# A change to a kernel

A Trainium2 kernel in raw Bass. Each change is traced through the code before it is run; then its result is given, and at the end why.

## The inputs

From the reference program:

~~~python
D_MODEL = 1024
BATCH = 1
SEQ = 2048
DEPTH = 1
CONV_WIDTH = D_MODEL // 2
CONV_KERNEL = 31
SSM_WIDTH = D_MODEL // 2
SSM_GROUP = 16
SSM_GROUPS = SSM_WIDTH // SSM_GROUP
SSM_STATE = 64
FFN_HIDDEN = ((8 * D_MODEL + 3 * 256 - 1) // (3 * 256)) * 256
IN_COLS = 2 * CONV_WIDTH + SSM_WIDTH + 2 * D_MODEL
N_MOD = 6
EPS = 1e-6
DT_MIN = 1e-3
DT_MAX = 1e-1
kernel_name = "hybrid_conv_s5_gated_block"
_drawn_inputs = setup_inputs
def setup_inputs(seed: int = 0) -> dict:
    key = jax.random.key(seed)
    ks = jax.random.split(key, 32)
    f32 = jnp.float32
    L, D, G, P, H = DEPTH, D_MODEL, SSM_GROUPS, SSM_STATE, SSM_GROUP
    def nrm(k, shape, fan_in):
        return jax.random.normal(k, shape, f32) * fan_in ** -0.5
    def gain(k, shape):
        return 1.0 + 0.05 * jax.random.normal(k, shape, f32)
    n_idx = jnp.arange(P, dtype=f32)
    a_re = -0.5 + 0.01 * jax.random.normal(ks[8], (L, G, P), f32)
    a_im = math.pi * n_idx[None, None, :] + 0.01 * jax.random.normal(ks[9], (L, G, P), f32)
    log_dt = jax.random.uniform(ks[10], (L, G), f32, math.log(DT_MIN), math.log(DT_MAX))
    return {
        "x": jax.random.normal(ks[0], (BATCH, SEQ, D), f32),
        "c": jax.random.normal(ks[1], (BATCH, D), f32),
        "w_ada": nrm(ks[2], (L, D, N_MOD * D), D) * 0.5,
        "b_ada": 0.02 * jax.random.normal(ks[3], (L, N_MOD * D), f32),
        "norm1_g": gain(ks[4], (L, D)),
        "w_in": nrm(ks[5], (L, D, IN_COLS), D),
        "conv_w": nrm(ks[6], (L, CONV_KERNEL, CONV_WIDTH), CONV_KERNEL),
        "conv_b": 0.02 * jax.random.normal(ks[7], (L, CONV_WIDTH), f32),
        "conv_ln_g": gain(ks[11], (L, CONV_WIDTH)),
        "conv_ln_b": 0.02 * jax.random.normal(ks[12], (L, CONV_WIDTH), f32),
        "conv_proj": nrm(ks[13], (L, CONV_WIDTH, D), CONV_WIDTH),
        "ssm_a_re": a_re,
        "ssm_a_im": a_im,
        "ssm_b_re": nrm(ks[14], (L, G, P, H), 2 * H),
        "ssm_b_im": nrm(ks[15], (L, G, P, H), 2 * H),
        "ssm_c_re": nrm(ks[16], (L, G, H, P), P),
        "ssm_c_im": nrm(ks[17], (L, G, H, P), P),
        "ssm_d": jax.random.normal(ks[18], (L, SSM_WIDTH), f32),
        "ssm_log_dt": log_dt,
        "ssm_glu": nrm(ks[19], (L, SSM_WIDTH, 2 * D), SSM_WIDTH),
        "w_out": nrm(ks[20], (L, D, D), D),
        "norm2_g": gain(ks[21], (L, D)),
        "w_ffn_in": nrm(ks[22], (L, D, 2 * FFN_HIDDEN), D),
        "w_ffn_out": nrm(ks[23], (L, FFN_HIDDEN, D), FFN_HIDDEN),
        "final_g": gain(ks[24], (D,)),
    }
def setup_inputs(seed=0):
    import zlib
    import numpy as np
    out = dict(_drawn_inputs(seed))
    spreads = {}
    factors = {'b_ada': 3.234,
     'norm1_g': 8.0,
     'conv_b': 8.0,
     'conv_ln_g': 8.0,
     'conv_ln_b': 25.82,
     'ssm_a_re': 64.0,
     'ssm_a_im': 64.0,
     'ssm_b_re': 64.0,
     'ssm_b_im': 64.0,
     'ssm_c_re': 64.0,
     'ssm_c_im': 64.0,
     'ssm_log_dt': 64.0,
     'norm2_g': 3.82}
    for name, (base, spread) in spreads.items():
        noise = np.random.default_rng([zlib.crc32(name.encode()), seed]).standard_normal(out[name].shape)
        drawn = base * np.exp(spread * noise) if base else spread * noise
        out[name] = __import__('jax').numpy.asarray(drawn.astype(out[name].dtype))
    for name, factor in factors.items():
        out[name] = (out[name] * factor).astype(out[name].dtype)
    return out
~~~

## The kernel

This version passes the check below. Parts that the changes do not touch are left out, as marked.

~~~python
from contextlib import ExitStack
import numpy as np
import concourse.bass as bass
from concourse import mybir
ALU = mybir.AluOpType
ACT = mybir.ActivationFunctionType
F32 = mybir.dt.float32
F32R = mybir.dt.float32r
BF16 = mybir.dt.bfloat16
I32 = mybir.dt.int32
P = 128
EPS = 1e-6
class Steps:
    def __init__(self, sem, stages):
        self.sem, self.at, self.names, self.next = sem, {}, dict(stages), {}
# ... lines 16 to 22 left out
    def step(self, stage, name):
        want = self.names[stage][self.next[stage]]
        assert want == name, f"{stage}: {name} where {want} stands"
        self.next[stage] += 1
        return self.sem, 1
    def after(self, stage, name):
        return self.sem, self.at[stage, name]
# ... lines 30 to 32 left out
def build(nc, x, c, w_ada, b_ada, norm1_g, w_in, conv_w, conv_b, conv_ln_g, conv_ln_b, conv_proj,
          ssm_a_re, ssm_a_im, ssm_b_re, ssm_b_im, ssm_c_re, ssm_c_im, ssm_d, ssm_log_dt, ssm_glu,
          w_out, norm2_g, w_ffn_in, w_ffn_out, final_g, out):
    SEQ, D = x.shape[1], x.shape[2]
    TAPS, CW = conv_w.shape[1], conv_w.shape[2]
    G, NST, HG = ssm_b_re.shape[1:]
    FF = w_ffn_out.shape[1]
    SW = G * HG
    TB = 512
    NB = SEQ // TB
    TT = TB // P
    KD = D // P
    KC = CW // P
    KS = SW // P
    KF = FF // P
    T = P // HG
    NC = TB // T
# ... lines 50 to 53 left out
    CH = 1024
    HALF = D // 2
    ADA = 8
    SLABS = [(k, h, r) for h in range(2) for r in range(2) for k in range(2)]
    RAW, SPL = 3, 2
# ... lines 59 to 67 left out
    WEIGHT_CHUNKS = [("in", o_gl + i * P) for i in range(2 * KD)]
# ... lines 69 to 72 left out
    WEIGHT_CHUNKS = [first + WEIGHT_CHUNKS for first in FIRST_CHUNKS]
    NW = len(WEIGHT_CHUNKS[0])
# ... lines 75 to 79 left out
    for part in range(NB):
# ... lines 81 to 90 left out
    NG = SEQ // (2 * TB)
# ... lines 92 to 99 left out
    KH2 = KF // 2
    NP = 7 * NG
    N2 = NP * KH2
    OW, HR = 4, 7
# ... lines 104 to 108 left out
    K_PARTS = [(k, min(k + 3, KF // 2)) for k in range(0, KF // 2, 3)]
# ... lines 110 to 126 left out
    with ExitStack() as ctx:
# ... lines 128 to 138 left out
        raw = [place(f"raw{s}", [P, CH]) for s in range(RAW)]
        w_hi = [place(f"w_hi{s}", [P, CH], F32R) for s in range(SPL)]
# ... lines 141 to 170 left out
        mag_k = place("mag_k", [P, G, NC + 1])
# ... lines 172 to 204 left out
        mag_t = place("mag_t", [P, G])
# ... lines 206 to 240 left out
        x3 = [[place(f"x3_{half}{i}", [P, D], at=x3_at[4 * half + i]) for i in range(TT)] for half in R2]
        fgb = place("fgb", [P, D], at=dt_at)
# ... lines 243 to 254 left out
        vm, = early(ync_at, mc_at, ("vm", [P, G, T + 1, HG]))
        ktmp, = early(wst_at, spare_at, ("ktmp", [P, G, NC + 1]))
        wm, = early(ms_at, end_kept, ("wm", [P, G, T, HG]))
        sv, jexp, jer, jei, b1, ptmp, modrow, zc, dvec, ddiag, zt, one_row, turns = early(
            mc_at, ms_at, ("sv", [P, 12, G]), ("jexp", [P, T + 1, G]), ("jer", [P, T + 1, G]),
            ("jei", [P, T + 1, G]), ("b1", [P, G, HG]), ("ptmp", [P, G, HG]), ("modrow", [4, HALF]),
            ("zc", [P, KD, 7]), ("dvec", [HG, G]), ("ddiag", [HG, G, HG]), ("zt", [P, P]),
            ("one_row", [P, 7]), ("turns", [P, 2]))
        kst, = early(ms_at, end_kept, ("kst", [HG, G, T, HG]))
        ada = [place(f"ada{s}", [P, KD // 2, HALF], at=a) for s, a in enumerate(
# ... lines 265 to 270 left out
        def sem(name):
            return ctx.enter_context(nc.semaphore(name))
        R = range
# ... lines 274 to 278 left out
        GY, GE = [9] + [8] * (NB - 1), [13] * NB
        pair = lambda p: (2 * p, 2 * p + 1)
        gl = lambda lo, hi: [f"gl{i}" for i in R(lo, hi)]
        TURN = [[0, 1, 2], [3, 4, 5], [6, 7], []]
        MADE = ["g1", "sh2", "sc2", "g2"]
        by_row = lambda b: MADE[b][0] == "g"
        ad = lambda b: ["ad0", "ad1"] if by_row(b) else ["ad0"]
        def pe_steps(b):
            ssm_in_ = lambda *ms: [f"us{m}" for m in ms]
            conv_in = lambda *ms: [f"u{a}{m}" for m in ms for a in "ag"]
            quarters = [f"S{q}" for q in R(NQ)]
            if b == 0:
                names = ssm_in_(*R(KS)) + conv_in(0) + ["ct0", "ct1"] + [f"wt{n}" for n in R(8)] + conv_in(1, 2)
# ... lines 292 to 305 left out
                    names += [f"h{k}" for k in TURN[j]] if f == 0 else []
            return names
        pe_pro = ["v1", "ada1", "v0", "ada3", "ada5", "ada6", "ada7", "sums", "mt"] + h_steps[0:4] + ["bx"] + h_steps[4:] + ["v2"]
        pe_mix = [pe_steps(b) for b in R(NB)]
# ... lines 310 to 316 stand in the diff
            names += gl(0, GY[b])
            for q in R(NQ):
                names += [f"Y{q}", f"gl{GY[b] + q}"]
            names += gl(GY[b] + NQ, GE[b]) + [f"{a}{m}" for m in R(KS) for a in ("gh", "ge")] + gl(GE[b], 2 * KD)
# ... lines 321 to 324 left out
            return names + [f"mh{m}" for m in R(KD)] + h_act
        act_pro = ["cs", "dt"] + norm_act + [f"nx{i}" for i in R(TT)] + ["ej", "m8", "sj", "cj"] + h_act
        scal = Steps(sem("scalar_done"), [("pro", act_pro)] + [(b, act_steps(b)) for b in R(NB)])
# ... lines 328 to 334 stand in the diff
            if b == 0:
                names = ["u0", "u1", "u2"] + taps(CONV[b][0]) + ["u3"] + taps(CONV[b][1]) + ["in"]
            else:
                names = ["u0"] + taps(CONV[b][0]) + ["u1"] + taps(CONV[b][1]) + ["u2", "in"]
# ... lines 339 to 343 left out
            names += ["dc1", "dc2", "dc3"] + taps(CONV[b][2])
            ysl = [f"ysl{m}" for m in R(KS)]
            names += (ysl + taps(CONV[b][3]) + ["halo"] if b == 0 else ["halo"] + ysl) + ["s11", "s12", "s13"]
# ... lines 347 to 357 left out
        vec = Steps(sem("vector_done"), [("pro", ["nms", "nr"] + h_dve)] + [(b, dve_steps(b)) for b in R(NB)])
# ... lines 359 to 364 left out
        for n in R(8):
            FIXED[f"wt{n}"], FIXED[f"kk{n}"] = (6, 2, 3)[n % 3], 6 + n % 2
        for i in R(TT):
            FIXED[f"o1{i}"] = 4 + i
        for st, names in [("pro", pe_pro)] + list(enumerate(pe_mix)):
# ... lines 370 to 384 left out
        def reader(stage, n):
            if n[:2] in ("us", "gl", "zb", "ug", "wt", "kk", "ad") or n[0] in "SY":
# ... lines 387 to 390 left out
                                     "za": "mt" + n[2:], "o0": "ob" + n[1:], "o1": "ob" + n[1:]}[n[:2]])
        def bank_free(stage, n):
            use = uses[plan[stage, n]]
            j = use.index((stage, n))
            return reader(*use[j - 1]) if j else None
        raw_in = [sem(f"raw_in{s}") for s in R(RAW)]
        hi_done = sem("hi_done")
        split_done = sem("split_done")
        ssm_in = [sem(f"ssm_in{s}") for s in R(SSM)]
        turned_in = [sem(f"turned_in{q}") for q in R(NQ)]
        carry_in = sem("carry_in")
        xs_in = sem("xs_in")
        uz_out, u8_in, y_out, yz_in = ([sem(f"{n}{m}") for m in R(KS)] for n in ("uz_out", "u8_in", "y_out", "yz_in"))
# ... lines 404 to 424 left out
        outs = Steps(sem("outs_done"), [(g, i4("W") + i4("C11 sum", "C11 gated", "C11 rows") + i4("U2", "U3")
                                         + i4("U4", "C22 sum", "C22 gated", "C22 rows")
                                         + i4("C12 sum", "C12 gated", "C12 rows", "U3 gated", "U3 rows")
                                         + i4("C21 rows")) for g in R(NG)])
        x3_in = [sem(f"x3_in{n}") for n in R(2)]
        final_act, final_dve = sem("final_act"), sem("final_dve")
        half_scaled_g, half_rows = sem("half_scaled_g"), sem("half_rows")
        ENDS = [(0, 2), (2, TT)]
        end_act = Steps(sem("end_act_done"), [(n, [f"stat{i}" for i in R(*e)] + ["root"] + [f"right{i}" for i in R(*e)])
                                              for n, e in enumerate(ENDS)])
        end_dve = Steps(sem("end_dve_done"), [(n, ["mean", "over"] + [f"row{i}" for i in R(*e)])
                                              for n, e in enumerate(ENDS)])
# ... lines 437 to 450 left out
        def step_done(n):
            p, k = divmod(n, KH2)
            return (KH2 + 3) * p + (k + 1 if k < KH2 - 1 else KH2 + 3)
# ... lines 454 to 477 left out
        chunk_used = []
        for b, names in enumerate(pe_mix):
            chunk_used.append([tensor.after(b, n) for n in names if n[:2] in ("us", "gl", "ua", "ug", "oc")
                               or n in ("o03", "o13") or (n[:2] in ("cp", "za", "zb") and int(n[2]) % 2)])
# ... lines 482 to 485 left out
        def _(dve):
            v = nc.vector
            def link(ins, name=None):
                mark["n"] = mark.get("n", 0) + 1
                ins.then_inc(pro_v, 1)
                dve.wait_ge(pro_v, mark["n"])
                if name:
                    mark[name] = mark["n"]
# ... lines 494 to 515 left out
            def low(lo, src, hi, stage, step):
                v.tensor_tensor(lo, src, hi.bitcast(F32), ALU.subtract).then_inc(*vec.step(stage, step))
# ... lines 518 to 540 left out
            dve.wait_ge(*tensor.after("pro", "v1"))
# ... lines 542 to 561 left out
            dve.wait_ge(*tensor.after("pro", "v0"))
# ... lines 563 to 567 left out
            link(v.tensor_tensor(jexp[:], iota_f[:, 0:T + 1].unsqueeze(2).broadcast_to([P, T + 1, G]),
                                 lg.unsqueeze(1).broadcast_to([P, T + 1, G]), ALU.mult))
            link(v.tensor_tensor(th, dt, ai, ALU.mult))
            reduce_angle(th, th, t0)
            angles(jarg[:, 0, :, :], jarg[:, 1, :, :], jtmp[:], th, T + 1, "jargs")
            dve.wait_ge(*tensor.after("pro", "sums"))
            link(v.tensor_copy(modrow[:], bank[7][0:4, :]), "modrow")
            dve.wait_ge(*tensor.after("pro", "mt"))
# ... lines 576 to 605 left out
            def by_h(a):
                return a.unsqueeze(2).broadcast_to([P, G, HG])
            grouped = lambda i: bank[i][:].rearrange("p (g h) -> p g h", h=HG)
            first, second, part = grouped(4), grouped(5), grouped(6)
            dve.wait_ge(*tensor.after("pro", "bx"))
            link(v.tensor_tensor(b1[:], first, by_h(qr), ALU.mult))
            link(v.tensor_tensor(ptmp[:], first, by_h(qi), ALU.mult))
# ... lines 613 to 615 left out
            link(v.tensor_copy(bank[4][:], flat2(b1)))
            link(v.tensor_tensor(second, second, by_h(qr), ALU.mult))
            link(v.scalar_tensor_tensor(out=bank[5][:], in0=bank[5][:], scalar=sign[:, 0:1], in1=flat2(ptmp),
# ... lines 619 to 627 stand in the diff
            reduce_angle(ph, ph, t0)
            wide = lambda a: a[:].rearrange("p a b -> p (a b)")
            link(v.tensor_tensor(sin_t[:], iota_f[:].unsqueeze(1).broadcast_to([P, G, NC + 1]),
                                 ph.unsqueeze(2).broadcast_to([P, G, NC + 1]), ALU.mult), "angles")
            def reduce_turns():
                dve.wait_ge(*scal.after(0, "kt"))
# ... lines 634 to 636 left out
                link(v.tensor_scalar(wide(sin_t), wide(sin_t), PI_, -PI_, ALU.min, ALU.max), "kargs")
            def gated(b, m):
                dve.wait_ge(*scal.after(b, f"ug{m}"))
# ... lines 640 to 645 stand in the diff
            def skip_term():
                link(v.tensor_tensor(ddiag[:], ident[0:HG, 0:HG].unsqueeze(1).broadcast_to([HG, G, HG]),
                                     dvec[:].unsqueeze(2).broadcast_to([HG, G, HG]), ALU.mult))
# ... lines 649 to 654 left out
            for j in R(6):
                output_matrix(j)
            gated(0, 1)
# ... lines 658 to 665 stand in the diff
                             "T3": ("T2", ALU.subtract, "B11"), "B22": ("T2", ALU.add, "T1"),
                             "T4": ("B21", ALU.subtract, "T2")}[name]
                if name == "T1" and g == 0:
                    dve.wait_ge(stage_done, 4)
                    dve.wait_ge(*scal.after(NB - 1, f"h{KH - 1}"))
# ... lines 671 to 676 left out
                if name == "T3":
                    dve.wait_ge(xsum_done, xsum_count(g, "T2"))
                    if g == 0:
                        wait_self(NB - 1, f"hl{KH - 1}")
                if name == "B22":
                    dve.wait_ge(xlo_done, xcount(g, "T1"))
                if name == "T4":
                    dve.wait_ge(xlo_done, xcount(g, "B21")) if g else wait_self(NB - 1, f"hl{KD - 1}")
# ... lines 685 to 689 left out
            def mixers(b, last=False):
                def conv(part):
                    for t, m in CONV[b][part]:
# ... lines 693 to 705 left out
                def quarter(a, q, lo, hi_):
                    return a[:, q * GQ:(q + 1) * GQ, lo:hi_]
                def table(t, q, lo, hi_):
                    return t[:, q * GQ:(q + 1) * GQ, lo:hi_]
# ... lines 710 to 745 left out
                v.tensor_copy(carry[:], wst[:, :, NC]).then_inc(*vec.step(b, "last"))
# ... lines 747 to 760 left out
                v.tensor_tensor(carry[:], carry[:], cos_t[:, :, NC], ALU.mult).then_inc(*vec.step(b, "dc2"))
                wait_self(b, "dc2")
                v.tensor_tensor(carry[:], carry[:], ctmp[:], ALU.subtract).then_inc(*vec.step(b, "dc3"))
                if b == 0:
                    dve.wait_ge(mat_out, 16 * (1 + T))
# ... lines 766 to 877 left out
            def t_sum(k, name):
# ... lines 879 to 882 left out
                if name == "T1":
                    dve.wait_ge(wsrc_in, 32 * (k + 1))
                    dve.wait_ge(tw_out, 16 * k) if k else dve.wait_ge(xlo_done, xcount(NG - 1, "T4"))
# ... lines 886 to 890 left out
                if name == "T4":
                    dve.wait_ge(*scal.after(NB - 1, "ad1"))
# ... lines 893 to 983 left out
            def combine(p, i):
# ... lines 985 to 987 left out
                def step(dst, x1, x2, op, name, after=None):
                    if after:
                        dve.wait_ge(*outs.after(g, f"{after}{i}"))
                    v.tensor_tensor(dst, x1, x2, op).then_inc(*outs.step(g, f"{name}{i}"))
                def rows_of(quarter_name, half, f, src, first):
                    cols = slice(f * HALF, (f + 1) * HALF)
                    if first:
                        step(src, src, g2b[:, cols], ALU.mult, f"{quarter_name} gated", f"{quarter_name} sum")
                    row = x3[half][i][:, cols]
# ... lines 997 to 1021 left out
                elif name == "M4":
                    row = x3[1][i][:, 0:HALF]
                    step(row, row, prod, ALU.add, "C21 rows", "U3 rows")
            def final_over(g, half):
                blk = 2 * g + half
                dve.wait_ge(final_act, 5 * blk + TT)
                v.tensor_scalar(ss[:], ss[:], 1.0 / D, EPS, ALU.mult, ALU.add).then_inc(final_dve, 1)
                dve.wait_ge(final_act, 5 * blk + TT + 1)
                v.reciprocal(rs[:], sd[:]).then_inc(final_dve, 1)
            def final_row(g, half, i):
# ... lines 1032 to 1034 left out
                row = x3[half][i][:]
                v.scalar_tensor_tensor(out=row, in0=row, scalar=rs[:, i:i + 1], in1=fgb[:],
                                       op0=ALU.mult, op1=ALU.mult).then_inc(final_dve, 1)
            def end_rows(n):
                lo_, hi_ = ENDS[n]
                part = slice(lo_, hi_)
                dve.wait_ge(*end_act.after(n, f"stat{hi_ - 1}"))
# ... lines 1042 to 1049 stand in the diff
                    row = x3[1][i][:, 0:HALF]
                    v.scalar_tensor_tensor(out=row, in0=row, scalar=rs[:, i:i + 1], in1=fgb[:, 0:HALF],
                                           op0=ALU.mult, op1=ALU.mult).then_inc(*end_dve.step(n, f"row{i}"))
            for n in R(N2):
                p, k = divmod(n, KH2)
                if n + 2 < N2:
# ... lines 1056 to 1064 left out
            final_over(NG - 1, 0)
# ... lines 1066 to 1068 left out
            for n, (lo_, hi_) in enumerate(ENDS):
                for i in R(lo_, hi_):
                    combine(NP - 1, i)
                end_rows(n)
        @block.scalar
        def _(act):
# ... lines 1075 to 1078 left out
            for n, (row, src) in enumerate(((6 * KD, c[0]), (0, b_ada[0]), (7 * KD, norm1_g[0]), (8 * KD, norm2_g[0]),
# ... lines 1080 to 1108 left out
            for n, src in enumerate((ssm_a_re[0], ssm_a_im[0])):
                for half in R(2):
                    act.dma_start(nat_a[n * G:(n + 1) * G, half * NST:(half + 1) * NST], src).then_inc(poles_in, 16)
# ... lines 1112 to 1122 left out
            for i in R(TT):
                s.activation(xs[:, i, :], xs[:, i, :], ACT.Copy, scale=rs[:, i:i + 1]).then_inc(*scal.step("pro", f"nx{i}"))
            act.wait_ge(pro_v, mark["jargs"])
            s.activation(jexp[:], jexp[:], ACT.Exp).then_inc(*scal.step("pro", "ej"))
            s.activation(mag_t[:], sv[:, 4, :], ACT.Exp, scale=float(T)).then_inc(*scal.step("pro", "m8"))
# ... lines 1128 to 1131 left out
                h_tile("pro", k, 0)
            def state_matrix():
                for n in R(8):
                    act.wait_ge(*tensor.after(0, f"wt{n}"))
                    s.activation(wm[:, 4 * n:4 * n + 4, :, :].rearrange("p g s h -> p (g s h)"),
                                 bank[plan[0, f"wt{n}"]][:], ACT.Copy).then_inc(*scal.step(0, f"wt{n}"))
# ... lines 1138 to 1143 stand in the diff
                    .then_inc(*scal.step(0, "kr"))
                act.wait_ge(*scal.after(0, "kr"))
                s.activation(ktmp[:], ktmp[:], ACT.Identity, bias=turns[:, 1:2]).then_inc(*scal.step(0, "kt"))
# ... lines 1147 to 1152 left out
            def kernel_tiles():
                act.wait_ge(pro_v, mark["vm"])
                act.dma_start(vk_d[:, :, 0, :], vm[:, :, 1:, :].rearrange("p g s h -> p g (s h)")).then_inc(mat_out, 16)
                act.wait_ge(wt_out, 16)
                for n in R(8):
                    act.wait_ge(*tensor.after(0, f"kk{n}"))
                    s.activation(kst[:, 4 * n:4 * n + 4, :, :], bank[plan[0, f"kk{n}"]][0:HG, :]
                                 .rearrange("p (g s h) -> p g s h", g=4, s=T), ACT.Copy)\
                        .then_inc(*scal.step(0, f"kk{n}"))
            def store_kernel(*steps):
                act.wait_ge(pro_v, mark["kst"])
                act.wait_ge(zeros_in, 16)
                for t in steps:
                    act.dma_start(vk_d[t * HG:(t + 1) * HG, :, 1, t * HG:],
                                  kst[:, :, 0:T - t, :].rearrange("p g s h -> p g (s h)")).then_inc(mat_out, 16)
# ... lines 1168 to 1173 left out
            def x_high(g, name):
                if name in SUMS:
                    act.wait_ge(xsum_done, xsum_count(g, name))
                if g:
                    act.wait_ge(product_done, 7 * (g * NPAIR - 1) + PRODUCTS.index(name) + 1)
# ... lines 1179 to 1184 stand in the diff
                    s.activation(uz[:, m, :, :].rearrange("p s c -> p c s"),
                                 bank[plan[b, f"us{m}"]][:].rearrange("p (c s) -> p c s", s=T), ACT.Copy)\
                        .then_inc(*scal.step(b, f"us{m}"))
                    act.wait_ge(*scal.after(b, f"us{m}"))
                    act.dma_start(us_d[m * P:(m + 1) * P], uz[:, m, :, :]).then_inc(uz_out[m], 16)
                def ssm_turn(m):
                    act.wait_ge(uz_out[m], 16 * (b + 1))
                    for t in R(T):
# ... lines 1193 to 1228 left out
                for q in R(NQ):
                    act.wait_ge(*tensor.after(b, f"S{q}"))
                    s.activation(wst[:, q * GQ:(q + 1) * GQ, 1:], bank[plan[b, f"S{q}"]][:]
                                 .rearrange("p (g k) -> p g k", g=GQ), ACT.Copy).then_inc(*scal.step(b, f"S{q}"))
                    act.wait_ge(*scal.after(b, f"S{q}"))
                    exchange(dt_[q][:], wst[:, q * GQ:(q + 1) * GQ, 1:], turned_in[q])
                def gate(i):
                    if b == 0 and i == KD:
                        act.wait_ge(mat_out, 16 * (1 + T))
# ... lines 1238 to 1254 left out
                def load_output(m):
                    act.wait_ge(y_out[m], 16 * T * (b + 1))
                    act.dma_start(yz[:, m, :, :], ys_d[m * P:(m + 1) * P]).then_inc(yz_in[m], 16)
                for q in R(NQ):
                    act.wait_ge(*tensor.after(b, f"Y{q}"))
                    s.activation(u8[:, q * GQ:(q + 1) * GQ, :], bank[plan[b, f"Y{q}"]][:]
                                 .rearrange("p (g k) -> p g k", g=GQ), ACT.Copy).then_inc(*scal.step(b, f"Y{q}"))
# ... lines 1262 to 1330 left out
                if last:
                    act.wait_ge(rows2_dve, 2)
                    for i in R(TT):
                        s.activation(xs2[:, i, :], xs2[:, i, :], ACT.Copy, scale=rs2[:, i:i + 1]).then_inc(rows2_act, 1)
# ... lines 1335 to 1338 left out
                def modulation():
                    for name in ad(b):
# ... lines 1341 to 1344 left out
                        else:
                            first = (2 if MADE[b] == "sh2" else 3) * KD
                            dst, src = mod[:, first:first + KD], bank[plan[b, name]][:, 0:KD]
                        s.activation(dst, src, ACT.Copy, scale=float(CW)).then_inc(*scal.step(b, name))
                modulation()
                for m in R(KD):
                    act.wait_ge(*vec.after(b, f"ma{m}"))
                    s.activation(m_hi[:, m, :], bank[plan[b, f"cp{m}"]][:], ACT.Copy)\
                        .then_inc(*scal.step(b, f"mh{m}"))
                    if last and m in SECOND:
# ... lines 1355 to 1367 stand in the diff
                        act.dma_start(x2_d[bass.ds(b * TB + i * P, P), f * HALF:(f + 1) * HALF], xr[i][:])\
                            .then_inc(x2_out[i], 16)
                    if f == 0:
# ... lines 1371 to 1373 left out
            for b in R(NB - 1):
# ... lines 1375 to 1377 left out
            mixers(NB - 1, x2_d, 0, 1, last=True)
            def w_high(q, i):
# ... lines 1380 to 1389 left out
                elif i >= 3:
                    act.wait_ge(*tensor.after(NB - 1, "oc1" + str(KD // 2 - 2) if i < 5 else f"o1{TT - 1}"))
                s.activation(fw_hi[i][:], src, ACT.Copy).then_inc(whi_done, 1)
            def copy_product(q):
# ... lines 1394 to 1396 left out
                s.activation(fcopy[:], bank[0][:], ACT.Copy).then_inc(copy_done, 1)
# ... lines 1398 to 1409 left out
            def hid_high(n):
                p, k = divmod(n, KH2)
# ... lines 1412 to 1416 left out
                if n >= HR:
                    act.wait_ge(out_done, step_done(n - HR))
                else:
                    act.wait_ge(product_done, 7 * (N1 - 1) + n + 1)
                s.activation(hid_hi[n % HR][:], quarter[QUARTER[name]][:, k, :], ACT.Copy).then_inc(hid_hi_done, 1)
            def weight_high(n):
                act.wait_ge(fraw_in[n % 4], 16 * (N1 // 2 + n // 4 + 1))
                if n >= OW:
                    act.wait_ge(out_done, step_done(n - OW))
                elif n == 0:
                    act.wait_ge(tw_out, 16 * KH2)
                s.activation(ow_hi[n % OW][:], fraw[n % 4][:, 0:HALF], ACT.Copy).then_inc(ow_hi_done, 1)
# ... lines 1429 to 1490 left out
            def copy_m1(p, i):
# ... lines 1492 to 1495 left out
                s.activation(vsum[:, i, :], bank[OUT_BANKS[p % 2][i]][:], ACT.Copy).then_inc(v_copied, 1)
            def load_x3(g, half, tiles=R(TT)):
                for i in tiles:
                    row = (2 * g + half) * TB + i * P
                    act.dma_start(x3[half][i][:], x2_d[row:row + P, :]).then_inc(x3_in[half], 16)
            def final_stat(g, half, i):
                blk = 2 * g + half
                act.wait_ge(*outs.after(g, f"{('C12', 'C21')[half]} rows{i}"))
                if i:
                    act.wait_ge(final_act, 5 * blk + i)
                elif blk:
                    act.wait_ge(final_dve, 6 * (blk - 1) + 2)
                if blk == 2 * NG - 2 and i == 0:
                    act.wait_ge(part_squares, TT)
                s.activation(junk[:], x3[half][i][:], ACT.Square, accum_out=ss[:, i:i + 1]).then_inc(final_act, 1)
            def second_squares(i):
                act.wait_ge(*outs.after(NG - 1, f"C22 rows{i}"))
                if i:
                    act.wait_ge(part_squares, i)
                s.activation(junk[:, 0:HALF], x3[1][i][:, HALF:], ACT.Square, accum_out=ss2[:, i:i + 1])\
                    .then_inc(part_squares, 1)
            def final_root(g, half):
                blk = 2 * g + half
                act.wait_ge(final_dve, 6 * blk + 1)
                s.activation(sd[:], ss[:], ACT.Sqrt).then_inc(final_act, 1)
            def end_rows(n):
                lo_, hi_ = ENDS[n]
                part = slice(lo_, hi_)
                for i in R(lo_, hi_):
                    act.wait_ge(*outs.after(NG - 1, f"C21 rows{i}"))
                    if i > lo_:
                        act.wait_ge(*end_act.after(n, f"stat{i - 1}"))
                    elif n == 0:
                        act.wait_ge(final_act, 5 * (2 * NG - 1))
                        act.wait_ge(final_dve, 6 * (2 * NG - 2) + 2)
                    else:
                        act.wait_ge(*end_act.after(n - 1, f"stat{lo_ - 1}"))
                    s.activation(junk[:, 0:HALF], x3[1][i][:, 0:HALF], ACT.Square, accum_out=ss[:, i:i + 1])\
                        .then_inc(*end_act.step(n, f"stat{i}"))
                act.wait_ge(*end_dve.after(n, "mean"))
                if n == 0:
                    act.wait_ge(final_dve, 6 * (2 * NG - 2) + 2)
                s.activation(sd[:, part], ss[:, part], ACT.Sqrt).then_inc(*end_act.step(n, "root"))
                act.wait_ge(*end_dve.after(n, "over"))
                for i in R(lo_, hi_):
                    act.wait_ge(part_scaled_g, i + 1)
                    s.activation(x3[1][i][:, HALF:], xg[:, i, :], ACT.Copy, scale=rs[:, i:i + 1])\
                        .then_inc(*end_act.step(n, f"right{i}"))
                for i in R(lo_, hi_):
                    act.wait_ge(*end_act.after(n, f"right{i}"))
                    act.dma_start(out_d[SEQ - TB + i * P:SEQ - TB + (i + 1) * P, HALF:], x3[1][i][:, HALF:])\
                        .then_inc(rows_out[1], 16)
            def store_rows(g, half):
                blk = 2 * g + half
                for i in R(TT):
                    act.wait_ge(final_dve, 6 * blk + 3 + i)
                    act.dma_start(out_d[blk * TB + i * P:blk * TB + (i + 1) * P, :], x3[half][i][:])\
                        .then_inc(rows_out[half], 16)
            for n in R(N2):
                p, k = divmod(n, KH2)
                if n >= 4:
                    hid_high(n)
                if n - HR + OW >= 2:
                    weight_high(n - HR + OW)
                if p == 0 and k == 8:
# ... lines 1561 to 1563 left out
                    act.dma_start(fgb[:], final_g.partition_broadcast(P)).then_inc(fg_in, 16)
                if p in (2, 3) and k < TT:
                    load_x3(0, p - 2, R(k, k + 1))
                if p % 7 == 1 and 6 <= k < 6 + TT:
# ... lines 1568 to 1574 stand in the diff
                if p >= 7 and p % 7 < 2 and k == 2:
                    final_root(p // 7 - 1, p % 7)
                if p >= 7 and p % 7 < 2 and k == 7:
                    store_rows(p // 7 - 1, p % 7)
                if p in (8, 9) and k == 8:
                    act.wait_ge(rows_out[p - 8], 64)
                    load_x3(1, p - 8)
            def half_row(i):
                if i == 0:
# ... lines 1584 to 1595 stand in the diff
        @block.tensor
        def _(pe):
            t = nc.tensor
# ... lines 1599 to 1601 left out
                t.transpose(dst[:, 0:rows], src[:], ident[0:rows, 0:rows]).then_inc(*tensor.step("pro", f"v{n}"))
# ... lines 1603 to 1612 left out
                ins.then_inc(*tensor.step("pro", f"ada{n}"))
# ... lines 1614 to 1619 left out
            for r, name in enumerate(("slab2", "slab4")):
# ... lines 1621 to 1623 left out
            ins.then_inc(*tensor.step("pro", "sums"))
# ... lines 1625 to 1627 left out
            ins.then_inc(*tensor.step("pro", "mt"))
# ... lines 1629 to 1648 left out
            ins.then_inc(*tensor.step("pro", "bx"))
# ... lines 1650 to 1654 left out
            def state_matrix():
# ... lines 1656 to 1661 left out
                for n in R(8):
                    wait_bank(0, f"wt{n}")
# ... lines 1664 to 1666 left out
                    ins.then_inc(*tensor.step(0, f"wt{n}"))
            def kernel_tiles():
                pe.wait_ge(pro_v, mark["vm"])
# ... lines 1670 to 1680 left out
            def mixers(b, last=False):
                chunk = [0]
                def next_chunk():
                    chunk[0] += 1
                    pe.wait_ge(split_done, RAW + b * NW + chunk[0])
                    return (chunk[0] - 1) % SPL
                def layer(name, ws, first_col, width, kt, xh, xl):
                    wait_bank(b, name)
                    hi = w_hi[ws][:].rearrange("p (k n) -> p k n", n=width)
# ... lines 1690 to 1726 left out
                for q in R(NQ):
                    pe.wait_ge(u8_in[q], 16 * T * (b + 1))
# ... lines 1729 to 1758 left out
                pe.wait_ge(*vec.after(b, f"ysl{KS - 1}"))
# ... lines 1760 to 1834 left out
            pe.wait_ge(*vec.after(NB - 1, f"ob0{TT - 1}"))
            def product(q, i):
                g, n = divmod(q, NPAIR)
                name = PRODUCTS[i]
                if n == 0:
                    if g == 0 and name in ("B11", "B21"):
                        pe.wait_ge(*vec.after(NB - 1, f"hl{KD - 1}"))
# ... lines 1842 to 1844 left out
                if q == 0:
                    pe.wait_ge(*vec.after(NB - 1, f"ob{i // 4}{i % 4}"))
# ... lines 1847 to 1856 left out
            def turn_rows(rp, n):
                pe.wait_ge(rows_dve, 4 * rp + 4)
                if rp == 0 and n == 0:
                    pe.wait_ge(*vec.after(NB - 1, "ob13"))
# ... lines 1861 to 1913 left out
        def _(pool):
# ... lines 1915 to 1919 left out
            g.iota(iota_i[:], pattern=[[1, NC + 1]], base=0, channel_multiplier=0).then_inc(consts, 1)
# ... lines 1921 to 1927 left out
            g.memset(mag_k[:, :, 0:1], 0.0).then_inc(consts, 1)
# ... lines 1929 to 1943 left out
            def scale_part(part, k, half):
                cols = slice(half * HALF, (half + 1) * HALF)
                factor = (cact[:, k:k + 1] if k < KD else part128[:]).broadcast_to([P, HALF])
                pool.wait_ge(part_in[half], 16 * (NA * part + k + 1))
                if k == 0 and half == 0:
                    pool.wait_ge(*(tensor.after(part - 1, ad(part - 1)[-1]) if part else tensor.after("pro", "mt")))
# ... lines 1950 to 1957 left out
            for b in R(NB):
                for w in R(NW):
                    pool.wait_ge(raw_in[w % RAW], 16 * (b * (NW // RAW) + w // RAW + 1))
                    if w >= SPL:
                        pool.wait_ge(*chunk_used[b][w - SPL])
# ... lines 1963 to 1969 stand in the diff
                        for (op, k, half), at in zip(PIECES, PIECE_AT[part]):
                            if at == (b, w) and op == "mul":
                                scale_part(part, k, half)
                            elif at == (b, w):
                                add_part(part, k, half)
            pool.wait_ge(*vec.after(NB - 1, f"ml{KD - 1}"))
# ... lines 1976 to 2004 left out
            for n in R(N2):
                i = n - (NP - 1) * KH2 - 3
                if 0 <= i < TT:
                    pool.wait_ge(hid_lo_done, low_count(NG - 1, "M5", KH2 - 1))
# ... lines 2009 to 2021 stand in the diff
                col = kind * D + half * HALF
                sp.dma_start(ada[n % ADA][:], ada_d[:, rows * KD // 2:(rows + 1) * KD // 2, col:col + HALF])\
                    .then_inc(ada_in[n % ADA], 16)
            def load_small():
# ... lines 2026 to 2028 left out
                for n, (re, im) in enumerate(((ssm_c_re, ssm_c_im), (ssm_c_im, ssm_c_re))):
# ... lines 2030 to 2035 left out
                sp.dma_start(vk_d[:, :, 1, :], zt[:].unsqueeze(1).broadcast_to([P, G, P])).then_inc(zeros_in, 16)
            def load_part(part, k, half):
# ... lines 2038 to 2041 left out
                lo_ = (2 + part) * D + half * HALF
                src = ada_d[:, k, lo_:lo_ + HALF] if k < KD else b_ada[0][lo_:lo_ + HALF].partition_broadcast(P)
                sp.dma_start(ada_part[:, half * HALF:(half + 1) * HALF], src).then_inc(part_in[half], 16)
            part_loads = {}
            for part in R(NB):
                for k in R(NA):
                    for half in R2:
                        n = 4
                        if part or k:
# ... lines 2051 to 2053 left out
                            n = NW * blk + w + 4
                        part_loads.setdefault(n, []).append((part, k, half))
            def load(b, n, key):
                dst = raw[n % RAW]
                sp.wait_ge(split_done, b * NW + n + 1)
# ... lines 2059 to 2066 left out
                sp.dma_start(d, src).then_inc(raw_in[n % RAW], 16)
            for b in R(NB):
                ssm_user = [f"S{q}" for q in R(NQ)] + [f"Y{q}" for q in R(NQ) for _ in R(2)]
                def load_ssm(n):
# ... lines 2071 to 2080 left out
                    if b == 0 and n == NQ:
                        sp.wait_ge(mat_out, 16 * (1 + T))
# ... lines 2083 to 2099 left out
            def load_pair(q):
                for up in R(2):
# ... lines 2102 to 2104 left out
                    elif r < RAW:
                        sp.wait_ge(split_done, NB * NW + r + 1)
                    else:
                        sp.wait_ge(*vec.after(NB - 1, f"oa1{TT - 1}"))
# ... lines 2109 to 2117 left out
            def load_rows(rp):
                if rp == 0:
                    for i in R(TT):
                        sp.wait_ge(x2_out[i], 1 + 16 * 2 * NB)
# ... lines 2122 to 2126 left out
            def load_wsrc(k):
                if k:
                    sp.wait_ge(tsum_done, 5 * k)
                else:
                    sp.wait_ge(xlo_done, xcount(NG - 1, "T3"))
# ... lines 2132 to 2137 left out
            def load_out(n):
# ... lines 2139 to 2144 left out
                if src in TSUMS:
                    sp.wait_ge(tw_out, 16 * KH2)
# ... lines 2147 to 2151 left out
            def load_quarter(g, name, j):
                lo_, hi_ = K_PARTS[j]
                half, khalf = divmod("abcd".index(name), 2)
                if g:
                    sp.wait_ge(hid_lo_done, low_count(g - 1, {"a": "M5", "b": "M3", "c": "M3", "d": "M4"}[name], hi_ - 1))
                elif name == "a":
                    sp.wait_ge(xlo_done, xcount(NG - 1, "T4"))
# ... lines 2159 to 2167 left out
            for i in R(TT):
                sp.wait_ge(*vec.after(NB - 1, f"ob1{i}"))
# ... lines 2170 to 2205 left out
            for i in R(TT):
                sp.wait_ge(half_rows, i + 1)
# ... lines 2208 to 2233 left out
~~~

## The check

Each version is built for the chip and then run in the instruction-level simulator with its race detector on. The run must end, and the outputs must be finite and agree with the reference within bounds. A version can fail by a data race, a semaphore race, a deadlock, NaN or inf, wrong values, a read of memory that it has not written, or a refusal by the build. The simulator fills memory that was never written with NaN and refuses most reads of bytes that still belong to an earlier tile. The race detector takes semaphore waits and drains, with what follows from them, as order. Queue order serves between TensorE's matmuls and transposes, except in the row-tile case below; on another engine it does not order a compute instruction's write after an earlier compute instruction's read, whatever the distance. It also counts as data races, when nothing orders them, two engines on one PSUM bank and 32-partition quadrant, reads included; two matmuls from different row tiles of one tiling mode into one bank and quadrant; and two Pool instructions in which different Q7 cores both read or both write the same 16 partitions, the cores being counted from each operand's start partition. A wait on an engine's compute instruction covers its earlier compute instructions. Most reads of SBUF or PSUM bytes last written under another tensor's name are refused, padding included.

## Change 1, to the kernel above

~~~diff
--- before.py
+++ after.py
@@ -310,7 +310,7 @@
         tensor = Steps(sem("tensor_done"), [("pro", pe_pro)] + list(enumerate(pe_mix)))
         def act_steps(b):
             if b == 0:
-                names = [f"us{m}" for m in R(KS)] + ["ug0"] + [f"wt{n}" for n in R(8)] + ["kr", "kt", "ug1", "ug2"]
+                names = [f"us{m}" for m in R(KS)] + ["ug0"] + [f"wt{n}" for n in R(8)] + ["mk", "kr", "kt", "ug1", "ug2"]
                 names += [f"kk{n}" for n in R(8)] + ["ka", "sk", "ck", "ug3"] + [f"S{q}" for q in R(NQ)]
             else:
                 names = ["ug0", "us0", "us1", "ug1", "us2", "us3", "ug2"] + [f"S{q}" for q in R(NQ)] + ["ug3"]
@@ -328,7 +328,7 @@
         tile_taps = lambda m, lo=0, hi=TAPS: [(t, m) for t in R(lo, hi)]
         tiles_23 = [tm for t in R(TAPS) for tm in ((t, 2), (t, 3))]
         tiles_01 = [tm for t in R(TAPS) for tm in ((t, 0), (t, 1))]
-        CONV = [[tiles_01[:10], tiles_01[10:24], tiles_01[24:] + tiles_23[:-14], tiles_23[-14:]]]
+        CONV = [[tiles_01[:10], tiles_01[10:24], tiles_01[24:] + tiles_23[:-22], tiles_23[-22:]]]
         CONV += [[tile_taps(0), tile_taps(1), tiles_23, []]] * (NB - 1)
         taps = lambda part: [f"c{t}_{m}" for t, m in part]
         def dve_steps(b):
@@ -619,9 +619,12 @@
                                         op0=ALU.mult, op1=ALU.subtract))
             for s in R(T):
                 j = T - 1 - s
+                if j == 0:
+                    link(v.tensor_copy(wm[:, :, s, :], first), "wm")
+                    break
                 link(v.tensor_tensor(wm[:, :, s, :], first, by_h(jer[:, j, :]), ALU.mult))
                 link(v.tensor_tensor(part, second, by_h(jei[:, j, :]), ALU.mult))
-                link(v.tensor_tensor(wm[:, :, s, :], wm[:, :, s, :], part, ALU.add), "wm" if s == T - 1 else None)
+                link(v.tensor_tensor(wm[:, :, s, :], wm[:, :, s, :], part, ALU.add))
             dve.wait_ge(*tensor.after("pro", "v2"))
             link(v.tensor_copy(cwt[:].rearrange("p m t -> p (m t)"), bank[7][:, 0:KC * TAPS]), "cwt")
             link(v.tensor_scalar(ph, th, float(T), None, ALU.mult))
@@ -640,6 +643,9 @@
                 v.tensor_tensor(uc[:, m, HALO:], bank[plan[b, f"ua{m}"]][:], tr[m][:], ALU.mult)\
                     .then_inc(*vec.step(b, f"u{m}"))
             def output_matrix(j):
+                if j == 0:
+                    link(v.tensor_copy(vm[:, :, 0, :], first))
+                    return
                 link(v.tensor_tensor(vm[:, :, j, :], first, by_h(jer[:, j, :]), ALU.mult))
                 link(v.tensor_tensor(grouped(7), second, by_h(jei[:, j, :]), ALU.mult))
                 link(v.tensor_tensor(vm[:, :, j, :], vm[:, :, j, :], grouped(7), ALU.add), "vm" if j == T else None)
@@ -658,8 +664,6 @@
             for j in R(6, T + 1):
                 output_matrix(j)
             reduce_turns()
-            dve.wait_ge(*scal.after("pro", "m8"))
-            link(v.tensor_copy(mag_k[:, :, 1:], mag_t[:].unsqueeze(2).broadcast_to([P, G, NC])))
             gated(0, 2)
             def x_sum(g, name):
                 a, op, b_ = {"T1": ("B12", ALU.subtract, "B11"), "T2": ("X22", ALU.subtract, "T1"),
@@ -1042,8 +1046,7 @@
                 v.scalar_tensor_tensor(out=ss[:, part], in0=ss[:, part], scalar=1.0 / D, in1=ss2[:, part],
                                        op0=ALU.mult, op1=ALU.add).then_inc(*end_dve.step(n, "mean"))
                 dve.wait_ge(*end_act.after(n, "root"))
-                if n == 0:
-                    dve.wait_ge(half_rows, TT)
+                dve.wait_ge(half_rows, hi_)
                 v.reciprocal(rs[:, part], sd[:, part]).then_inc(*end_dve.step(n, "over"))
                 dve.wait_ge(*end_dve.after(n, "over"))
                 for i in R(lo_, hi_):
@@ -1138,6 +1141,9 @@
                 act.wait_ge(*scal.after(0, "wt7"))
                 act.dma_start(wt_d, wm[:].rearrange("p g s h -> p g (s h)")).then_inc(wt_out, 16)
             def angle_turns():
+                act.wait_ge(*scal.after("pro", "m8"))
+                s.activation(mag_k[:, :, 1:], mag_t[:].unsqueeze(2).broadcast_to([P, G, NC]), ACT.Copy)\
+                    .then_inc(*scal.step(0, "mk"))
                 act.wait_ge(pro_v, mark["angles"])
                 act.wait_ge(turns_set, 2)
                 s.activation(ktmp[:], sin_t[:], ACT.Identity, scale=float(1 / (2 * np.pi)), bias=turns[:, 0:1])\
@@ -1179,6 +1185,10 @@
                 elif name in ("B22", "T4"):
                     act.wait_ge(*tensor.after(NB - 1, f"o1{TT - 1}"))
                 s.activation(flat(xc_hi[name]), staged(g, name), ACT.Copy).then_inc(xhi_done, 1)
+            def out_high(w):
+                act.wait_ge(raw_in[w % RAW], 16 * ((NB - 1) * (NW // RAW) + w // RAW + 1))
+                act.wait_ge(*chunk_used[NB - 1][w - SPL])
+                s.activation(w_hi[w % SPL][:], raw[w % RAW][:], ACT.Copy).then_inc(hi_done, 1)
             def mixers(b, next_x, row, which, last=False):
                 def ssm_input(m):
                     act.wait_ge(*tensor.after(b, f"us{m}"))
@@ -1355,13 +1365,18 @@
                         second_half(*SECOND[m])
                 for k in R(KD):
                     if last:
+                        if k in (0, 3, 6):
+                            out_high(NW - 6 + k // 3)
                         group_tile(b, k)
                     else:
                         h_tile(b, k, which)
                 if last:
                     x_high(0, "T1")
+                    out_high(NW - 3)
                     x_high(0, "T2")
+                    out_high(NW - 2)
                     x_high(0, "T3")
+                    out_high(NW - 1)
                 for f in R(1 if last else 2):
                     for i in R(TT):
                         act.wait_ge(*vec.after(b, f"ob{f}{i}"))
@@ -1568,7 +1583,7 @@
                     copy_m1(p - 1, k - 6)
                 if p == NP - 1 and 2 <= k < 2 + TT:
                     second_squares(k - 2)
-                if p % 7 == 6 and 7 <= k < 7 + TT:
+                if p % 7 == 6 and p < NP - 1 and 7 <= k < 7 + TT:
                     final_stat(p // 7, 0, k - 7)
                 if p and p % 7 == 0 and 7 <= k < 7 + TT:
                     final_stat(p // 7 - 1, 1, k - 7)
@@ -1584,12 +1599,14 @@
                     act.wait_ge(final_dve, 6 * (2 * NG - 2) + 2)
                 act.wait_ge(half_scaled_g, i + 1)
                 s.activation(x3[0][i][:], x3[0][i][:], ACT.Copy, scale=rs[:, i:i + 1]).then_inc(half_rows, 1)
+            for i, n in enumerate(R(N2 - HR + OW, N2)):
+                final_stat(NG - 1, 0, i)
+                weight_high(n)
+            final_stat(NG - 1, 0, TT - 1)
             final_root(NG - 1, 0)
-            for i, n in enumerate(R(N2 - HR + OW, N2)):
-                weight_high(n)
-                half_row(i)
-            half_row(TT - 1)
-            for n in R(len(ENDS)):
+            for n, (lo_, hi_) in enumerate(ENDS):
+                for i in R(lo_, hi_):
+                    half_row(i)
                 end_rows(n)
             act.wait_ge(rows_out[0], 64 * NG)
             act.wait_ge(rows_out[1], 64 * (NG + 1))
@@ -1963,7 +1980,8 @@
                     elif b:
                         pool.wait_ge(*chunk_used[b - 1][NW - SPL + w])
                     src, hi, lo = raw[w % RAW], w_hi[w % SPL], w_lo[w % SPL]
-                    g.tensor_copy(hi[:], src[:]).then_inc(hi_done, 1)
+                    if b < NB - 1 or w < NW - 6:
+                        g.tensor_copy(hi[:], src[:]).then_inc(hi_done, 1)
                     pool.wait_ge(hi_done, b * NW + w + 1)
                     g.tensor_tensor(lo[:], src[:], hi[:].bitcast(F32), ALU.subtract).then_inc(split_done, 1)
                     for part in R(NB):
@@ -2009,13 +2027,12 @@
                     pool.wait_ge(fg_in, 16)
                     pool.wait_ge(*outs.after(NG - 1, f"C22 rows{i}"))
                     g.tensor_tensor(xg[:, i, :], x3[1][i][:, HALF:], fgb[:, HALF:], ALU.mult).then_inc(part_scaled_g, 1)
-                i = n - (NP - 1) * KH2 - 7
-                if 0 <= i < TT:
-                    pool.wait_ge(final_act, 5 * (2 * NG - 2) + i + 1)
-                    g.tensor_tensor(x3[0][i][:], x3[0][i][:], fgb[:], ALU.mult).then_inc(half_scaled_g, 1)
                 pool.wait_ge(ow_hi_done, n + 1)
                 g.tensor_tensor(ow_lo[n % OW][:], fraw[n % 4][:, 0:HALF], ow_hi[n % OW][:].bitcast(F32), ALU.subtract)\
                     .then_inc(ow_lo_done, 1)
+                for i in {N2 - 4: [0], N2 - 3: [1], N2 - 1: [2, 3]}.get(n, []):
+                    pool.wait_ge(final_act, 5 * (2 * NG - 2) + i + 1)
+                    g.tensor_tensor(x3[0][i][:], x3[0][i][:], fgb[:], ALU.mult).then_inc(half_scaled_g, 1)
         @block.sync
         def _(sp):
             for n, (kind, half, rows) in enumerate(SLABS):
~~~

### Trace

1. Hunks in order.
   - `act_steps(0)`: name "mk" added after "wt7".
   - `CONV[0]`: 8 more taps move from part 2 to part 3.
   - `wm`: for `j == 0` a copy of `first` (bank 4) replaces three ops.
   - `output_matrix(0)`: copy of `first` into `vm[:, :, 0, :]`.
   - DVE copy into `mag_k` and its wait on "m8" removed.
   - DVE `end_rows`: `half_rows` wait becomes `hi_` for each part.
   - ACT `angle_turns`: writes `mag_k[:, :, 1:]`, step "mk".
   - ACT `out_high(w)` defined: writes `w_hi`, increments `hi_done`.
   - ACT `mixers`: calls `out_high` for the last six chunks.
   - ACT tail: `final_stat(NG-1, 0, i)` moved, and `half_row` regrouped.
   - Pool: no `hi` copy for the last block's last six chunks.
   - Pool: scaling of `x3[0]` moved after `ow_lo`, at n = N2-4, N2-3, N2-1.

2. "mk" first. Does the list match the calls? After wt0..wt7 the list gives mk, kr, kt, and `angle_turns` issues mk, kr, kt. Shapes: `mag_t` [P,G] broadcast to [P,G,64], and `mag_k[:, :, 1:]` is [P,G,64], NC = 512/8. `mag_t` is written by the "m8" step, on which ACT waits. Pool's memset covers column 0 only, so the bytes are disjoint. Can DVE read `mag_k` too early now? `reduce_turns` waits on "kt", a later ACT step than mk, so it covers mk as well as m8. The removed wait leaves no gap for DVE work after `reduce_turns`.

3. Taps. `tiles_01` and `tiles_23` hold 62 pairs each. The parts are 10, 14, 38+40 = 78, and 22, sum 124. Names and issue both use `CONV[b][part]`, and part 3 stands after ysl in the list. The count closes.

4. Matrices at j = 0. `jexp` is iota times lg, so 0 there; its exponential is 1 and the angle is 0. Then first*1 + second*0 = first. `wm` at s = 7 is the last trip, so `break` drops nothing and the "wm" mark is on the copy. The "vm" mark is set at j = T, untouched. VectorE reading one PSUM tensor and writing SBUF is legal. `mark` counts change at build time together with the waits that use them.

5. `out_high` against the PE order. The out projection has 8 chunks of [128,1024]. Names filtered into `chunk_used` include "oc", "o03" and "o13"; the line `"oc1" + str(KD // 2 - 2)` indicates oc10..oc12 before o13. So NW-8..NW-1 are oc00, oc01, oc02, o03, oc10, oc11, oc12, o13. The calls at k = 0, 3, 6 wait on oc00, oc01, oc02. `TURN` places h0-h2, h3-h5, h6-h7 with those steps, so the ACT order fits and no cycle shows. The calls for NW-3, NW-2, NW-1 wait on o03, oc10, oc11, whose weights are already produced by earlier ACT calls. The left-out wait lines limit that check to what is visible.

6. Slots of `w_hi`. For w = NW-6 the slot last held NW-8. PE's use of NW-8 waits on its `split_done`, which Pool raises after reading `hi`; `chunk_used[NW-8]` therefore covers both readers. `raw` is covered by `raw_in`, and its next load waits on `split_done`, raised by Pool after waiting on `hi_done`. Memory reuse closes.

7. The counts of `hi_done`. Let base = (NB-1)*NW. Pool at w = NW-7 still issues `g.tensor_copy(hi[:], src[:]).then_inc(hi_done, 1)`, which should raise the count to base+NW-6, then waits `hi_done >= base+NW-6`. ACT's `out_high(NW-6)` adds the next one, meant for base+NW-5. Is ACT's increment held until Pool's copy of NW-7 is complete?

8. Its waits are these. `raw_in[(NW-6) % 3]`: the load of chunk n waits `split_done >= b*NW+n+1`; PE's `RAW + b*NW + chunk` shows an offset of RAW, so that is the split of chunk n-3 = NW-9. `chunk_used[NW-1-7]`, that is NW-8: oc00, for which `next_chunk` waits `split_done >= RAW + base + NW-7`, the split of chunk NW-8. Pool's copy of NW-7 is issued after that split, so neither wait covers it.

9. Does an earlier ACT wait cover it? The ones before k = 0 are ad steps, "ma" steps of DVE and `second_half`. The "ma" steps rest on cp chunks, at most NW-9. Pool's copy of NW-7 itself waits on `chunk_used[NW-9]`, which comes after the cp chunks, and nothing printed passes its completion to ACT. After releasing NW-8, Pool copies NW-7 while PE runs oc00; both run freely.

10. Consequence. If ACT's copy of NW-6 completes first, `hi_done` stands at base+NW-6 with Pool's own increment missing. Pool's wait for NW-7 is then met by ACT's increment, and `tensor_tensor` would subtract a `hi` still being written. The Trainium skill's GPSIMD page says a Pool instruction's completion is what gates a semaphore waiter, and consecutive Pool instructions are no barrier between cores. Pool's queue does not repair it. Later, `out_high(NW-5)` waits on oc01, which needs the split of NW-7, so that boundary and the following ACT increments are ordered. The hand-over at NW-7/NW-6 is the only ambiguous value.

11. The tail. ACT now runs stat0, weight N2-3, stat1, weight N2-2, stat2, weight N2-1, stat3. Pool needs stat0 after its N2-4, stat1 after N2-3, and stats 2 and 3 after N2-1; each follows weights ACT has already produced, so no cycle. `final_stat` i = 0 waits `part_squares` TT for `junk`. DVE's `rs[:, 0:2]` waits for `half_rows` 2 and `rs[:, 2:4]` for 4, matching the columns `half_row` reads. ACT issues rows 0 and 1 before `end_rows(0)`, so the DVE wait is met. This closes.

12. Weighing. The schedule probably runs in the intended order in time, and values would then be right, but the detector does not accept order in time. Two engines raise `hi_done` without order across Pool's wait at chunk NW-7. The forecast is a semaphore race there; the possible early read of `hi` is its consequence and ranks behind it. The residual doubt is in the left-out PE waits before oc00.

Verdict before the run: it fails with a semaphore race (chance of passing: 22 in 100).

### Result

The version failed with a semaphore race.

~~~text
SemaphoreRace: Activation (I-6255) increments semaphore 106:hi_done from 186 to 187 and is not ordered after Pool (I-22784)'s wait for it >= 186, which can be met by Pool (I-22782) (incremented it to 186) and also by this update: on hardware the wait may pass after either.
~~~

## Trying a fix

Steps 7 to 10 found it: Pool's wait for hi_done >= 186 follows its copy of chunk NW-7, while Activation's `out_high(NW-6)` raises 186 to 187 unordered. The repair must hold that copy until the preceding chunk's `split_done`, which Pool raises only after its wait.

~~~diff
--- before.py
+++ after.py
@@ -1189,4 +1189,5 @@
                 act.wait_ge(raw_in[w % RAW], 16 * ((NB - 1) * (NW // RAW) + w // RAW + 1))
                 act.wait_ge(*chunk_used[NB - 1][w - SPL])
+                act.wait_ge(split_done, RAW + (NB - 1) * NW + w)
                 s.activation(w_hi[w % SPL][:], raw[w % RAW][:], ACT.Copy).then_inc(hi_done, 1)
             def mixers(b, next_x, row, which, last=False):
~~~

The count RAW + (NB - 1) * NW + w matches the wait in `next_chunk` and stands for the split of chunk w-1. Each Activation increment then follows Pool's wait for the chunk before. That split needs only tensor steps and high copies that come earlier, so no cycle shows. The risks are left-out lines around `split_done` and a second fault, perhaps in the regrouped tail, that the race hid. Chance of passing: 85 in 100.

The patched version passed the check.

The run confirms that the added wait settles the hand-over; the patched version was not run on a chip. It cures the fault but adds more order than needed: only `out_high(NW - 6)` needed it, and all six calls lose the overlap with Pool's preceding subtract. "Must hold that copy" until `split_done` is too strong: a wait by Activation for the `hi_done` count that Pool's copy of NW-7 raises would order the increment too, and a separate counter would also do. "Needs only tensor steps and high copies" is false: Pool also waits on `raw_in`.

## Why change 1 failed

For a wait for at least a count, an increment that it did not count but that could meet it instead must be ordered after the wait, or after the increments that it counted; the message applies this rule. Before the change Pool alone raised and awaited `hi_done` on the printed lines. Harm on a chip is unclear: the wait could pass early, but the GPSIMD page warns of a different core's writes, and copy and subtract cover the same `[P, CH]` partitions.

The trace in hindsight. The forecast was right, and steps 7 to 9 decided it. Step 10's "Pool's queue does not repair it" holds for the check, which takes no queue order alone between Pool's copy and subtract here, but the page it cites does not carry it to the chip: that page warns of partitions that a different core wrote, and here `hi[:]` is written and read over the same partitions, so a stale read is not established.

The left-out PE waits before oc00, named as the residual doubt, supplied no order. Step 5 also leaned on left-out lines for the chunk order and `TURN` placement. The tail of step 11 met no objection once the patched version passed, though no run tested it alone.

To carry over. When some increments of a counted semaphore move to another engine, check at the hand-over value whether the new engine's increment past it is ordered after the wait for that value, or after the increments that this wait counts. Waits that reach only to a chunk before the one whose copy raises that value, here NW-8, do not give that order.
